# A change to a kernel

A Trainium2 kernel in Tile. Each change is traced through the code before it is run; then its result is given, and at the end why.

## The inputs

From the reference program:

~~~python
D_MODEL = 1024
BATCH = 1
SEQ = 2048
DEPTH = 2
N_MIXERS = 2
N_GLA = (DEPTH + 1) // N_MIXERS
N_RWKV = DEPTH // N_MIXERS
GLA_HEADS = 4
GLA_KEY_WIDTH = D_MODEL // 2
GLA_VAL_WIDTH = D_MODEL
GLA_DK = GLA_KEY_WIDTH // GLA_HEADS
GLA_DV = GLA_VAL_WIDTH // GLA_HEADS
GLA_GATE_RANK = 16
GLA_GATE_NORMALIZER = 16.0
GLA_CHUNK = 64
GLA_IN = 2 * GLA_KEY_WIDTH + 2 * GLA_VAL_WIDTH + GLA_GATE_RANK
RWKV_HEAD = 64
RWKV_WIDTH = D_MODEL
RWKV_HEADS = RWKV_WIDTH // RWKV_HEAD
RWKV_DECAY_RANK = 64
RWKV_ICLR_RANK = 64
RWKV_IN = 4 * RWKV_WIDTH + RWKV_DECAY_RANK + RWKV_ICLR_RANK
RMS_EPS = 1e-6
GN_EPS = 64e-5
kernel_name = "hybrid_gla_rwkv7_interleaved"
_first_inputs = setup_inputs
_narrow_inputs = setup_inputs
~~~

The reference program's inputs, by name, type and shape:

~~~text
x: float32 [1, 2048, 1024]
gla_pre_norm: float32 [1, 1024]
gla_w_in: float32 [1, 1024, 3088]
gla_w_alpha_up: float32 [1, 16, 512]
gla_b_alpha: float32 [1, 512]
gla_head_norm: float32 [1, 256]
gla_w_out: float32 [1, 1024, 1024]
gla_post_norm: float32 [1, 1024]
rwkv_pre_norm: float32 [1, 1024]
rwkv_w_in: float32 [1, 1024, 4224]
rwkv_mu: float32 [1, 4224]
rwkv_w0: float32 [1, 1024]
rwkv_w_decay_up: float32 [1, 64, 1024]
rwkv_a0: float32 [1, 1024]
rwkv_w_iclr_up: float32 [1, 64, 1024]
rwkv_k_k: float32 [1, 1024]
rwkv_k_a: float32 [1, 1024]
rwkv_r_k: float32 [1, 16, 64]
rwkv_ln_w: float32 [1, 1024]
rwkv_ln_b: float32 [1, 1024]
rwkv_w_out: float32 [1, 1024, 1024]
rwkv_post_norm: float32 [1, 1024]
~~~

## The kernel

This version passes the check below. Parts that the changes do not touch are left out, as marked.

~~~python
import math
from contextlib import ExitStack
import concourse.bass as bass
import concourse.tile as tile
from concourse import mybir
from concourse._compat import with_exitstack
F32 = mybir.dt.float32
F32R = mybir.dt.float32r
AF = mybir.ActivationFunctionType
ALU = mybir.AluOpType
PSUM = bass.MemoryType.PSUM
DRAM = bass.MemoryType.DRAM
P = 128
T = 2048
D = 1024
NK = D // P
HALF = 1024
NH = T // HALF
TB = 512
NTB = HALF // TB
C = 64
NC_ = TB // C
GH, GDK, GDV = 4, 128, 256
SC = 128
NS = TB // SC
NHP = 8
RMS_EPS = 1e-6
GN_EPS = 64e-5
KAPPA = math.exp(-0.5)
_INS = ["x", "gla_pre_norm", "gla_w_in", "gla_w_alpha_up", "gla_b_alpha", "gla_head_norm", "gla_w_out",
        "gla_post_norm", "rwkv_pre_norm", "rwkv_w_in", "rwkv_mu", "rwkv_w0", "rwkv_w_decay_up", "rwkv_a0",
        "rwkv_w_iclr_up", "rwkv_k_k", "rwkv_k_a", "rwkv_r_k", "rwkv_ln_w", "rwkv_ln_b", "rwkv_w_out",
        "rwkv_post_norm"]
_OUTS = [((1, T, D), "float32")]
class Trunk:
    def __init__(self, ctx, tc, ins, out):
        self.tc, self.nc, self.i, self.out = tc, tc.nc, ins, out
        self.sb = ctx.enter_context(tc.tile_pool(name="sb", bufs=1))
        self.pp = ctx.enter_context(tc.tile_pool(name="pp", bufs=1, space=PSUM))
        self.dr = ctx.enter_context(tc.tile_pool(name="dr", bufs=1, space=DRAM))
        self.n = 0
        self.last = {}
    BUFS = dict(R=4, ws=1, wh=2, wl=2, A=5, ra=3, ve=5, BK=5, bk=1, kx=3, rx=3, vx=2, sg=2, bv=2, ts=2, s=1, ce=1,
                a=1, kkx=1, sq=1, y=1, y2=1, AD=1, L=1, Tl=1, TD=1, TT=1, pp=1, wt=1, T=1, wa=1, up=2, st=4, cs=4, s1=8)
    PB = dict(pj=2, tp=2, x=1, ch=2, y=1)
    def t(self, tag, *shape, dt=F32):
        self.n += 1
        return self.sb.tile([P, *shape], dt, tag=tag, name=f"{tag}_{self.n}", bufs=self.BUFS[tag])
    def const(self, name, shape, dt=F32):
        return self.sb.tile(shape, dt, tag=name, name=name, bufs=1)
    def ps(self, tag, shape):
        self.n += 1
        return self.pp.tile(shape, F32, tag=tag, name=f"ps_{tag}_{self.n}", bufs=self.PB[tag])
    def mm(self, out, lhsT, rhs, start=True, stop=True):
        return self.nc.tensor.matmul(out, lhsT, rhs, start=start, stop=stop)
    def order(self, key, ins):
        prev = self.last.get(key)
        if prev is not None:
            self.tc.add_manual_dep(ins.ins, prev.ins.name,
                                   mybir.DependencyInfo(mybir.DependencyClass.NoSync, mybir.DependencyReason.DATA),
                                   reason="accumulation groups of one bank")
        self.last[key] = ins
    def mm3(self, out, lh, ll, rh, rl, nk, lsel, rsel, key=None, first=True, last=True):
        n = 3 * nk
        j = 0
        for k in range(nk):
            for a, b in ((lh, rh), (lh, rl), (ll, rh)):
                ins = self.mm(out, lsel(a, k), rsel(b, k), start=first and j == 0, stop=last and j == n - 1)
                if key is not None:
                    self.order(key, ins)
                j += 1
    def split(self, src, hi, lo):
        g = self.nc.gpsimd
        g.tensor_scalar(hi, src, 1.0, 0.0, op0=ALU.mult, op1=ALU.add)
        g.tensor_sub(lo, src, hi.bitcast(F32))
    def wblock(self, src, a, b):
        nc = self.nc
        w = a * b
        hi = self.t("wh", 1024, dt=F32R)
        lo = self.t("wl", 1024, dt=F32R)
        st = self.t("ws", 1024)[:, :w]
        nc.sync.dma_start(st.rearrange("p (k c) -> p k c", k=a), src.rearrange("(k p) c -> p k c", p=P))
        self.split(st, hi[:, :w], lo[:, :w])
        return (hi[:, :w].rearrange("p (k c) -> p k c", k=a), lo[:, :w].rearrange("p (k c) -> p k c", k=a))
    def setup(self):
        nc, i = self.nc, self.i
        g = nc.gpsimd
        nc.scalar.preload_act_table_set("natural_log_exp_and_others")
        ident = self.ident = self.const("ident", [P, P])
        g.memset(ident, 0.0)
        g.affine_select(out=ident, in_=ident, compare_op=ALU.not_equal, fill=1.0, base=0, pattern=[[-1, P]],
                        channel_multiplier=1)
        mk = self.mask = self.const("mask", [P, P])
        g.memset(mk, 1.0)
        for h in (0, 64):
            g.affine_select(out=mk[h:h + 64, 0:64], in_=mk[h:h + 64, 0:64], compare_op=ALU.is_gt, fill=0.0, base=0,
                            pattern=[[1, 64]], channel_multiplier=-1)
            g.affine_select(out=mk[h:h + 64, 64:128], in_=mk[h:h + 64, 64:128], compare_op=ALU.is_ge, fill=0.0,
                            base=0, pattern=[[1, 64]], channel_multiplier=-1)
        gm = self.gmask = self.t("AD", P)
# ... lines 101 to 117 left out
        X = mybir.AxisListType.X
# ... lines 119 to 128 left out
        rows = self.t("L", 1024)
# ... lines 130 to 157 left out
        self.x1 = [self.dr.tile([HALF, D], F32, tag=f"x1_{h}", name=f"x1_{h}", bufs=1) for h in range(NH)]
        self.h2 = [self.dr.tile([HALF, D], F32, tag=f"h2_{h}", name=f"h2_{h}", bufs=1) for h in range(NH)]
        self.ys = [[self.dr.tile([D, HALF], F32, tag=f"ys_{l}_{h}", name=f"ys_{l}_{h}", bufs=1) for h in range(NH)]
                   for l in range(2)]
    def rstd(self, ss, n):
        nc = self.nc
        w = ss.shape[1]
        u = self.t("s1", 8)
        nc.vector.tensor_scalar(u[:, 0:w], ss, 1.0 / n, RMS_EPS, op0=ALU.mult, op1=ALU.add)
        r = self.t("s1", 8)
        nc.gpsimd.tensor_tensor(r[:, 0:w], u[:, 0:w], self.nhalf.broadcast_to([P, w]), op=ALU.pow)
        return r[:, 0:w]
    def prenorm(self, src, gb, done):
        nc = self.nc
        hi = self.t("R", NK, TB, dt=F32R)
        lo = self.t("R", NK, TB, dt=F32R)
        done.append((hi, lo))
        n = 0
        for j in range(4):
            cols = slice(j * P, (j + 1) * P)
            xt = self.t(("bk", "L")[j % 2], D)
            nc.sync.dma_start(xt, src[cols, :])
            ss = self.t("s1", 8)
            nc.scalar.activation(lo[:, :, cols], xt.rearrange("p (k c) -> p k c", k=NK), AF.Square,
                                 accum_out=ss[:, 0:1])
            r = self.rstd(ss[:, 0:1], D)
            for kg in range(2):
                c2 = slice(kg * TB, (kg + 1) * TB)
                nc.vector.scalar_tensor_tensor(xt[:, c2], xt[:, c2], r, gb[kg], op0=ALU.mult, op1=ALU.mult)
            for kg in range(2):
                yield 0.2 + 0.1 * n
                tp = self.ps("tp", [P, 4, P])
                n += 1
# ... lines 191 to 195 left out
    def transposed(self, src, done):
        nc = self.nc
        n = 0
        for tb in range(NTB):
            hi = self.t("R", NK, TB, dt=F32R)
            lo = self.t("R", NK, TB, dt=F32R)
            for j in range(4):
                r0 = tb * TB + j * P
                xt = [self.t(t, TB) for t in ("kx", "rx")]
                for kg in range(2):
                    nc.sync.dma_start(xt[kg], src[r0:r0 + P, kg * TB:(kg + 1) * TB])
                for kg in range(2):
                    yield n / 16
                    n += 1
                    tp = self.ps("pj", [P, 4, P])
                    for k in range(4):
                        nc.tensor.transpose(tp[:, k, :], xt[kg][:, k * P:(k + 1) * P], self.ident)
                    o = hi[:, kg * 4:kg * 4 + 4, j * P:(j + 1) * P]
                    nc.scalar.copy(o, tp)
                    nc.vector.tensor_sub(lo[:, kg * 4:kg * 4 + 4, j * P:(j + 1) * P], tp, o.bitcast(F32))
            done.append((hi, lo))
    def outproj(self, ys, w, g, res, dst, g2=None, dst2=None):
        nc = self.nc
        gb = [self.t("ts", TB) for _ in range(2)]
        gb2 = [self.t("vx", TB) for _ in range(2)] if g2 is not None else None
        for v, t in ((g, gb), (g2, gb2)):
            for ch in range(2 if t else 0):
                nc.sync.dma_start(t[ch], v[0, ch * TB:(ch + 1) * TB].partition_broadcast(P))
        W = []
        for ch in range(2):
            rh = self.t("R", NK, TB, dt=F32R)
            rl = self.t("R", NK, TB, dt=F32R)
            for k in range(NK):
                st = self.t(("kx", "rx")[ch], TB)
                nc.sync.dma_start(st, w[k * P:(k + 1) * P, ch * TB:(ch + 1) * TB])
                nc.scalar.copy(rh[:, k, :], st)
                nc.vector.tensor_sub(rl[:, k, :], st, rh[:, k, :].bitcast(F32))
            W.append((rh, rl))
        c2 = lambda ch: slice(ch * TB, (ch + 1) * TB)
        for half in range(NH):
            for j in range(8):
                rows = slice(j * P, (j + 1) * P)
                lh, ll = self.wblock(ys[half][:, rows], NK, P)
                ss = self.t("s1", 8)
                py, o, xt = [], [], []
                for ch in range(2):
                    xt.append(self.t(("kx", "rx")[ch], TB))
                    nc.sync.dma_start(xt[ch], res[half][rows, c2(ch)])
                    py.append(self.ps(("pj", "tp")[ch], [P, TB]))
                    self.mm3(py[ch], lh, ll, *W[ch], NK, lambda a, k: a[:, k, :], lambda b, k: b[:, k, :])
                    o.append(self.t(("sq", "a")[ch], TB))
                    nc.scalar.activation(o[ch], py[ch], AF.Square, accum_out=ss[:, ch:ch + 1])
                nc.vector.tensor_add(ss[:, 2:3], ss[:, 0:1], ss[:, 1:2])
                r = self.rstd(ss[:, 2:3], D)
                for ch in range(2):
                    nc.vector.scalar_tensor_tensor(o[ch], py[ch], r, gb[ch], op0=ALU.mult, op1=ALU.mult)
                    nc.gpsimd.tensor_tensor(xt[ch], xt[ch], o[ch], op=ALU.add)
                    nc.sync.dma_start(dst[half][rows, c2(ch)], xt[ch])
                if g2 is None:
                    continue
                hs = [self.t(("kkx", "s")[ch], TB) for ch in range(2)]
                for ch in range(2):
                    nc.scalar.activation(hs[ch], xt[ch], AF.Square, accum_out=ss[:, 4 + ch:5 + ch])
                nc.vector.tensor_add(ss[:, 6:7], ss[:, 4:5], ss[:, 5:6])
                r = self.rstd(ss[:, 6:7], D)
                for ch in range(2):
                    nc.vector.scalar_tensor_tensor(hs[ch], xt[ch], r, gb2[ch], op0=ALU.mult, op1=ALU.mult)
                    nc.sync.dma_start(dst2[half][rows, c2(ch)], hs[ch])
    def sigmoid(self, o, src, bias=None):
        a = self.nc.scalar.activation
        if bias is None:
            a(o, src, AF.Exp, scale=-1.0)
        else:
            a(o, src, AF.Exp, scale=-1.0, bias=bias)
        a(o, o, AF.Ln, bias=self.one)
        a(o, o, AF.Exp, scale=-1.0)
    def gla(self):
        nc, i = self.nc, self.i
        w = i["gla_w_in"][0]
        gb = [self.t("bv", TB) for _ in range(2)]
        for kg in range(2):
            nc.sync.dma_start(gb[kg], i["gla_pre_norm"][0, kg * TB:(kg + 1) * TB].partition_broadcast(P))
        x = i["x"][0]
        hT = [[], []]
        pre = lambda half, tb: self.prenorm(x[half * HALF + tb * TB:half * HALF + (tb + 1) * TB, :], gb,
                                              hT[half])
        units = [(half, h, tbs) for half in range(NH)
                 for h, tbs in ((0, (0,)), (0, (1,)), (1, (0, 1)), (2, (0, 1)), (3, (0,)), (3, (1,)))]
        blocks, loaded = [], []
        for half, h, tbs in units:
            if h == 0:
                blocks.append((w[:, 3072:3088], NK, 16))
            o = (1024 + h * GDV, 1024 + h * GDV + P, h * P, 512 + h * P, 2048 + h * GDV, 2048 + h * GDV + P)
            blocks += [(w[:, c:c + P], NK, P) for c in o]
        def load():
            if blocks:
                loaded.append(self.wblock(*blocks.pop(0)))
        def take():
            load()
            return loaded.pop(0)
        load()
        self.merge(pre(0, 0))
        ads, prev = {}, []
        for u, (half, h, tbs) in enumerate(units):
            cur = []
            gens = [self.gla_rec(*p) for p in prev] + [self.gla_proj(u, half, h, tbs, hT[half], take, ads, cur)]
            if (h, tbs) == (0, (0,)):
                gens.append(pre(half, 1))
            if (h, tbs) == (3, (1,)) and half + 1 < NH:
                gens.append(pre(half + 1, 0))
            with self.tc.manual_schedule(engines={mybir.EngineType.PE}):
                self.merge(*gens)
            prev = [(half, h, tb, (k / len(tbs), 1 / len(tbs)), *c) for k, (tb, c) in enumerate(zip(tbs, cur))]
        self.merge(*(self.gla_rec(*p) for p in prev))
    def gla_proj(self, u, half, h, tbs, hT, take, ads, res):
# ... lines 311 to 313 left out
        def feat(pp, W, tb):
            nonlocal n
            for k in range(NK):
                yield n / tot
                n += 1
                for m, (a, b) in enumerate(((W[0], hT[tb][0]), (W[0], hT[tb][1]), (W[1], hT[tb][0]))):
                    self.mm(pp, a[:, k, :], b[:, k, :], start=k == 0 and m == 0, stop=k == NK - 1 and m == 2)
                if k == 2:
                    while late:
                        late.pop(0)()
        if h == 0:
            W = take()
# ... lines 326 to 366 left out
        for which in range(6):
            W = take()
# ... lines 369 to 377 left out
                    def tokmajor(vT=vT, v=o[2][:, :, b * P:(b + 1) * P]):
                        pt = self.ps("tp", [P, NS, SC])
                        for m in range(NS):
                            nc.tensor.transpose(pt[:, m, :], vT[:, m, :], self.ident)
                        nc.vector.tensor_copy(v, pt)
# ... lines 383 to 397 left out
    def gla_rec(self, half, h, tb, span, q, k, v, sg, f):
        nc = self.nc
        at = lambda p: span[0] + span[1] * p
        Q = self.Q[h]
# ... lines 402 to 414 left out
        nc.vector.tensor_mul(att[64:128, :, 64:128], pa[64:128, :, 64:128],
                             self.gmask[64:128, 64:128].unsqueeze(1).broadcast_to([64, NS, 64]))
        Qb = self.t("y2", 2, GDV)
        Qf = self.t("y", 2, GDV)
        Qn = Qb[:, 1, :]
        nc.gpsimd.tensor_scalar(Qn, Q, f[:, 4:5], 0.0, op0=ALU.mult, op1=ALU.add)
        og = [self.t("BK", 2, GDV) for _ in range(2)]
        ss = self.t("s1", 8)
        po = None
        for n in range(NS):
            yield at(0.22 + 0.15 * n)
            if n % 2 == 0:
                po = self.ps(("y", "x")[n // 2], [P, 2, GDV])
            key = po.tensor.name
            pS = self.ps("ch", [P, GDV])
            self.mm(pS, kt[:, n, :], v[:, n, :])
            self.order(key, self.mm(po[:, n % 2, :], att[:, n, :], v[:, n, :], stop=False))
            self.order(key, self.mm(po[:, n % 2, :], q[:, n, :], Qn, start=False))
            nc.gpsimd.tensor_scalar(Qf[:, n % 2, :], Qn, f[:, n:n + 1], 0.0, op0=ALU.mult, op1=ALU.add)
            Qn = Q if n == NS - 1 else Qb[:, n % 2, :]
            nc.vector.scalar_tensor_tensor(Qn, pS, f[:, n:n + 1], Qf[:, n % 2, :], op0=ALU.mult, op1=ALU.add)
            if n % 2 == 1:
# ... lines 437 to 440 left out
                for m in range(2):
                    nc.vector.tensor_scalar(o[:, m, :], po[:, m, :], r[:, m:m + 1], None, op0=ALU.mult)
        for b in range(2):
            yield at(0.9 + 0.05 * b)
            pt = self.ps("tp", [P, NS, SC])
            for n in range(NS):
                nc.tensor.transpose(pt[:, n, :], og[n // 2][:, n % 2, b * P:(b + 1) * P], self.ident)
            oT = self.t(("sq", "BK")[b], TB)
            nc.vector.scalar_tensor_tensor(oT, pt.rearrange("p a b -> p (a b)"), self.v["gh"][:, b:b + 1], sg[b],
                                           op0=ALU.mult, op1=ALU.mult)
            r0 = h * GDV + b * P
            nc.sync.dma_start(self.ys[0][half][r0:r0 + P, tb * TB:(tb + 1) * TB], oT)
    def shifted(self, pp, blk, o):
        nc = self.nc
        ts = self.t("ts", 520)
        cr = self.carr[:, blk:blk + 1]
        nc.scalar.activation(ts[:, 1:TB + 1], pp, AF.Copy, scale=self.v["mu"][:, blk:blk + 1])
        nc.gpsimd.tensor_scalar(ts[:, 0:1], cr, 1.0, 0.0, op0=ALU.mult, op1=ALU.add)
        nc.gpsimd.tensor_scalar(cr, ts[:, TB:TB + 1], 1.0, 0.0, op0=ALU.mult, op1=ALU.add)
        nc.vector.scalar_tensor_tensor(o, pp, self.v["omu"][:, blk:blk + 1], ts[:, 0:TB], op0=ALU.mult, op1=ALU.add)
    def projw(self, hT, W, blk, outs):
        wh, wl = W
        for tb in range(NTB):
            pp = self.ps("pj", [P, TB])
            n = 0
            for k in range(NK):
                for a, b in ((wh, hT[tb][0]), (wh, hT[tb][1]), (wl, hT[tb][0])):
                    if n % 4 == 0:
                        yield (tb + n / 24) / NTB
                    self.mm(pp, a[:, k, :], b[:, k, :], start=n == 0, stop=n == 3 * NK - 1)
                    n += 1
            self.shifted(pp, blk, outs[tb])
    def rwkv(self):
        nc, i = self.nc, self.i
        w = i["rwkv_w_in"][0]
        N = NHP * NTB
        off = dict(kx=8, rx=0, vx=16, sg=24, wa=32)
        hT, up, tiles, built, loaded = [[], []], {}, {}, {}, []
        blocks, fills = [], {}
        for half in range(NH):
            first = half * (N + 2) - 2
            fills[first] = [("wa", half, 0), ("kx", half, 0)]
            fills[first + 1] = [("rx", half, 0), ("vx", half, 0)]
            for hp in range(NHP):
                n = first + 2 + NTB * hp
                nx = hp + 1 < NHP
                fills[n] = [("kx", half, hp + 1), ("rx", half, hp + 1)] * nx
                fills[n + 1] = [("sg", half, hp)] + [("vx", half, hp + 1)] * nx
            fills[first + N].append(fills[first + N + 1].pop(0))
        for n in sorted(fills):
            blocks += fills[n]
        def load():
            if blocks:
                b = blocks.pop(0)
                blk = off[b[0]] + b[2]
                loaded.append((b, blk, self.wblock(w[:, blk * P:(blk + 1) * P], NK, P)))
        def fill(n):
            cnt = len(fills.get(n, ()))
            for b in range(cnt):
                key, blk, W = loaded.pop(0)
                load()
                name, half, hp = key
                if name == "wa":
                    wa = self.t("wa", HALF)
                    o = [wa[:, tb * TB:(tb + 1) * TB] for tb in range(NTB)]
                else:
                    o = [self.t(name, TB) for _ in range(NTB)]
                tiles[key] = o
                for p in self.projw(hT[half], W, blk, o):
                    yield (b + p) / cnt
                if name == "wa":
                    for tb in range(NTB):
                        z = o[tb][0:64, :]
                        nc.scalar.activation(z, z, AF.Exp, scale=-2.0)
                        nc.vector.tensor_scalar(z, z, 1.0, None, op0=ALU.add)
                        nc.vector.reciprocal(z, z)
                        nc.vector.tensor_scalar(z, z, 2.0, -1.0, op0=ALU.mult, op1=ALU.add)
        def where(n):
            half, m = divmod(n, N + 2)
            return (half, *divmod(m, NTB)) if half < NH and m < N else None
        def load_up(hp):
            up[hp] = self.t("up", P)
            nc.sync.dma_start(up[hp][0:64, :], i["rwkv_w_decay_up"][0, :, hp * P:(hp + 1) * P])
            nc.sync.dma_start(up[hp][64:128, :], i["rwkv_w_iclr_up"][0, :, hp * P:(hp + 1) * P])
        def build(n):
            half, hp, tb = where(n)
            k, r, v = (tiles[t, half, hp][tb] for t in ("kx", "rx", "vx"))
            if tb == 0:
                load_up((hp + 1) % NHP)
            built[n] = yield from self.rbuild(hp, tb, tiles["wa", half, 0][tb], up[hp], k, r, v)
        def solve(n):
            ra, A, BK, ve, bv, pc, AD = built[n]
            yield from self.rsolve(ra, A, BK, AD)
        def rec(n):
            half, hp, tb = where(n)
            ra, A, BK, ve, bv, pc, AD = built.pop(n)
            yield from self.rrec(half, hp, tb, tiles["sg", half, hp][tb], ra, A, BK, ve, bv, pc)
        self.merge(self.transposed(self.h2[0], hT[0]))
        load()
        load_up(0)
        for n in range(-2, NH * (N + 2)):
            with self.tc.manual_schedule(engines={mybir.EngineType.PE}):
                self.merge(*([rec(n - 2)] if n > 1 and where(n - 2) else []),
                           *([solve(n - 1)] if n > 0 and where(n - 1) else []),
                           *([build(n)] if n >= 0 and where(n) else []), fill(n),
                           *([self.transposed(self.h2[1], hT[1])] if n == N - 1 else []))
    def merge(self, *gens):
        act = [[next(g, None), j, g] for j, g in enumerate(gens)]
        while True:
            act = [a for a in act if a[0] is not None]
            if not act:
                return
            a = min(act, key=lambda a: (a[0], a[1]))
            a[0] = next(a[2], None)
    def rbuild(self, hp, tb, wa, up, kx, rx, vx):
        nc = self.nc
        act, dve, pool = nc.scalar, nc.vector, nc.gpsimd
        col = lambda n: self.v[n][:, hp:hp + 1]
        V3 = lambda a: a.rearrange("p (c t) -> p c t", c=NC_)
        f1 = lambda a: a.rearrange("p c t -> p (c t)")
        yield 0.0
        pw = self.ps("tp", [P, TB])
        self.mm(pw, up[0:64, :], wa[0:64, :])
        s = self.t("s", NC_, C + 1)
        pool.memset(s[:, :, 0:1], 0.0)
        self.sigmoid(s[:, :, 1:C + 1], V3(pw), col("nw0"))
        ce = self.t("ce", NC_, C + 1)
        dve.tensor_tensor_scan(f1(ce), self.m520, f1(s), 0.0, op0=ALU.mult, op1=ALU.add)
        em = V3(f1(s)[:, 0:TB])
        act.activation(em, ce[:, :, 1:C + 1], AF.Exp, scale=KAPPA)
        ep = ce
        act.activation(f1(ep), f1(ce), AF.Exp, scale=-KAPPA)
        pc = self.t("cs", 8)
        pool.tensor_scalar(pc, ep[:, :, C], 1.0, 0.0, op0=ALU.mult, op1=ALU.add)
        pa = self.ps("tp", [P, TB])
        self.mm(pa, up[64:128, :], wa[64:128, :])
        a = self.t("a", TB)
        self.sigmoid(a, pa, col("na0"))
        kkx = self.t("kkx", TB)
        pool.tensor_scalar(kkx, kx, col("kk"), 0.0, op0=ALU.mult, op1=ALU.add)
        sq = self.t("sq", TB)
        act.activation(sq, kkx, AF.Square)
        yield 0.1
        pn = self.ps("tp", [P, TB])
        self.mm(pn, self.bo, sq)
        act.activation(sq, pn, AF.Ln, scale=2.0 ** 30)
        act.activation(sq, sq, AF.Exp, scale=-0.5, bias=self.c15)
        dve.scalar_tensor_tensor(kkx, sq, 1e12, kkx, op0=ALU.min, op1=ALU.mult)
        ra = self.t("ra", NC_, 2 * C)
        pool.tensor_tensor(ra[:, :, 0:C], V3(kkx), ep[:, :, 0:C], op=ALU.mult)
        ae = sq
        pool.tensor_tensor(ae, a, f1(em), op=ALU.mult)
        bk = self.t("bk", NC_, 3 * C)
        dve.scalar_tensor_tensor(bk[:, :, 0:C], V3(kkx), -1.0, V3(ae), op0=ALU.mult, op1=ALU.mult)
        act.copy(bk[64:128, :, 2 * C:], bk[64:128, :, 0:C])
        pool.tensor_scalar(a, a, col("ka"), col("oka"), op0=ALU.mult, op1=ALU.add)
        pool.tensor_tensor(kx, kx, a, op=ALU.mult)
        dve.tensor_mul(bk[:, :, C:2 * C], V3(kx), em)
        dve.tensor_mul(ra[:, :, C:], V3(rx), ep[:, :, 1:C + 1])
        yield 0.3
        dve.scalar_tensor_tensor(rx, rx, col("rk"), kx, op0=ALU.mult, op1=ALU.mult)
        H = (slice(0, 64), slice(64, 128))
        pv = self.ps("tp", [P, NC_, C])
        for c in range(NC_):
            if c % 4 == 0:
                yield 0.56 + c * 0.01
            for h in range(2):
                self.mm(pv[H[1 - h], c, :], vx[H[h], c * C:(c + 1) * C], self.cen[H[h], :])
        ve = []
# ... lines 610 to 614 left out
        A = [self.t("A", 4, 2, 2 * C) for _ in range(2)]
        lh = (bk[H[0], :, 0:2 * C], bk[H[1], :, C:3 * C])
# ... lines 617 to 627 left out
        BK = [self.t("BK", 4, 2, C) for _ in range(2)]
# ... lines 629 to 640 left out
        bv = self.t("bv", TB)
        dve.tensor_mul(bv, pb, vx)
        AD = self.t("AD", 32, NC_)
# ... lines 644 to 649 left out
    def rsolve(self, ra, A, BK, AD):
        nc = self.nc
        act, dve, pool = nc.scalar, nc.vector, nc.gpsimd
        H = (slice(0, 64), slice(64, 128))
        yield 0.0
        L = self.t("L", 32, 32)
        dve.transpose(L, AD.unsqueeze(2).broadcast_to([P, 32, 4, NC_]))
        Lr = L.rearrange("p t (m r) -> p t m r", r=4)
        Tl = self.t("Tl", 32, 8)
        dve.tensor_scalar(Tl, Lr[:, :, :, 0], self.m4[:, 0:1], None, op0=ALU.mult)
        for r in range(1, 4):
            dve.scalar_tensor_tensor(Tl, Lr[:, :, :, r], self.m4[:, r:r + 1], Tl, op0=ALU.mult, op1=ALU.add)
        for s in range(1, 31):
            n, w = 31 - s, (s + 3) // 4
            u = self.t("pp", 72)[:, 0:n * w].rearrange("p (t m) -> p t m", t=n)
            dve.tensor_mul(u, L[:, s + 1:32, s:s + 1].broadcast_to([P, n, w]),
                           Tl[:, s:s + 1, 0:w].broadcast_to([P, n, w]))
            dve.tensor_add(Tl[:, s + 1:32, 0:w], Tl[:, s + 1:32, 0:w], u)
        TD = self.t("TD", NC_, 32)
        dve.transpose(TD.rearrange("p c (m r) -> p m r c", r=4), Tl.rearrange("p t m -> p m t"))
        pool.tensor_tensor(TD, TD, self.id32.unsqueeze(1).broadcast_to([P, NC_, 32]), op=ALU.add)
        TT = self.t("TT", NC_, 32)
        dve.transpose(TT.rearrange("p c j -> p (c j)"), TD.rearrange("p c j -> p (c j)"))
        yield 0.70
        pW = self.ps("x", [P, NC_, 32])
        for c in range(NC_):
            for h in range(2):
                a0, a1 = slice(64 * h, 64 * h + 32), slice(64 * h + 32, 64 * h + 64)
                self.mm(pW[a1, c, :], A[c // 4][a0, c % 4, h, 32:64], TD[a0, c, :])
        Wt = self.t("wt", NC_, 32)
        for h in range(2):
            a1 = slice(64 * h + 32, 64 * h + 64)
            act.copy(Wt[a1], pW[a1])
        Ti = self.t("T", NC_, C)
        pool.tensor_scalar(Ti[:, :, 0:32], TD, self.m01[:, 0:1], 0.0, op0=ALU.mult, op1=ALU.add)
        pool.tensor_scalar(Ti[:, :, 32:64], TD, self.m01[:, 1:2], 0.0, op0=ALU.mult, op1=ALU.add)
        yield 0.76
        pT = self.ps("x", [P, NC_, 32])
        for c in range(NC_):
            for h in range(2):
                a1 = slice(64 * h + 32, 64 * h + 64)
                self.mm(pT[a1, c, :], TT[a1, c, :], Wt[a1, c, :])
        for h in range(2):
            a1 = slice(64 * h + 32, 64 * h + 64)
            act.copy(Ti[a1, :, 0:32], pT[a1])
        for h in range(2):
            for cg in range(2):
                pool.tensor_scalar(A[cg][H[h], :, h, 0:C], ra[H[h], cg * 4:cg * 4 + 4, 0:C], 1.0, 0.0, op0=ALU.mult,
                                   op1=ALU.add)
        for cg in range(2):
            yield 0.83 + 0.07 * cg
            pX = self.ps("x", [P, 4, 2, C])
            for cc in range(4):
                c = cg * 4 + cc
                for h in range(2):
                    self.mm(pX[H[h], cc, 0, :], Ti[H[h], c, :], BK[cg][H[h], cc, h, :])
                    self.mm(pX[H[h], cc, 1, :], Ti[H[h], c, :], A[cg][H[h], cc, h, C:])
            for h in range(2):
                act.copy(BK[cg][H[h], :, h, :], pX[H[h], :, 0, :])
                act.copy(A[cg][H[h], :, h, C:], pX[H[h], :, 1, :])
    def rrec(self, half, hp, tb, g, ra, A, BK, ve, bv, pc):
        nc = self.nc
        act, dve, pool = nc.scalar, nc.vector, nc.gpsimd
        H = (slice(0, 64), slice(64, 128))
        col = lambda n: self.v[n][:, hp:hp + 1]
        yield 0.0
        S = self.S[:, hp, :]
        act.copy(ve[0][H[0], 0, 0, :], S[H[0]])
        act.copy(ve[0][H[1], 0, 1, :], S[H[1]])
        py = self.ps("y", [P, NC_, C])
        key = py.tensor.name
        for c in range(NC_):
            p_c = pc[:, c:c + 1]
            cg, cc = c // 4, c % 4
            yield 0.03 + c * 0.11
            pe = self.ps("ch", [P, C])
            for h in range(2):
                self.mm(pe[H[h]], A[cg][:, cc, h, 0:C], ve[cg][:, cc, h, :])
            act.copy(ve[cg][H[0], cc, 0, :], pe[H[0]])
            act.copy(ve[cg][H[1], cc, 1, :], pe[H[1]])
            yield 0.08 + c * 0.11
            pS = self.ps("ch", [P, C])
            for h in range(2):
                self.mm(pS[H[h]], BK[cg][:, cc, h, :], ve[cg][:, cc, h, :])
            sp = self.t("st", C)
            pool.tensor_scalar(sp, S, p_c, 0.0, op0=ALU.mult, op1=ALU.add)
            for h in range(2):
                self.order((key, h), self.mm(py[H[h], c, :], S[H[h]], ra[H[h], c, C:], stop=False))
                self.order((key, h), self.mm(py[H[h], c, :], ve[cg][:, cc, h, :], A[cg][:, cc, h, C:],
                                                  start=False))
            if c < NC_ - 1:
                for h in range(2):
                    dve.scalar_tensor_tensor(ve[(c + 1) // 4][H[h], (c + 1) % 4, h, :], pS[H[h]], p_c[H[h]], sp[H[h]], op0=ALU.mult,
                                             op1=ALU.add)
                Sn = self.t("st", C)
            else:
                Sn = self.S[:, hp, :]
            dve.scalar_tensor_tensor(Sn, pS, p_c, sp, op0=ALU.mult, op1=ALU.add)
            S = Sn
        y = self.t("y", TB)
        pyf = py.rearrange("p c t -> p (c t)")
        act.copy(y, pyf)
        y2 = self.t("y2", TB)
        act.activation(y2, pyf, AF.Square)
        yield 0.95
        pn = self.ps("ch", [P, TB])
        self.mm(pn, self.bo, y2)
        act.activation(y2, pn, AF.Ln, scale=1.0 / C, bias=self.geps)
        act.activation(y2, y2, AF.Exp, scale=-0.5)
        pool.tensor_tensor(y, y, y2, op=ALU.mult)
        dve.scalar_tensor_tensor(y, y, col("lw"), bv, op0=ALU.mult, op1=ALU.add)
        self.sigmoid(y2, g)
        pool.tensor_tensor(g, g, y2, op=ALU.mult)
        dve.scalar_tensor_tensor(y, y, col("lb"), g, op0=ALU.add, op1=ALU.mult)
        nc.sync.dma_start(self.ys[1][half][hp * P:(hp + 1) * P, tb * TB:(tb + 1) * TB], y)
@with_exitstack
def trunk_kernel(ctx: ExitStack, tc: tile.TileContext, ins: dict, out: bass.AP):
    k = Trunk(ctx, tc, ins, out)
    k.setup()
    rows = lambda a, h: a[0, h * HALF:(h + 1) * HALF, :]
    k.gla()
    both = lambda a: [rows(a, h) for h in range(NH)]
    k.outproj(k.ys[0], ins["gla_w_out"][0], ins["gla_post_norm"], both(ins["x"]), k.x1, ins["rwkv_pre_norm"], k.h2)
    k.rwkv()
    k.outproj(k.ys[1], ins["rwkv_w_out"][0], ins["rwkv_post_norm"], k.x1, both(out))
def kernel(**inputs):
    import numpy as _np
    import concourse.bacc as _bacc
    from concourse.bass_utils import run_bass_kernel_spmd as _run
    nc = _bacc.Bacc("TRN2", target_bir_lowering=False, num_devices=1)
    arrays, args = {}, {}
    for name in _INS:
        a = _np.ascontiguousarray(inputs[name])
        arrays[f"in_{name}_dram"] = a
        args[name] = nc.dram_tensor(f"in_{name}_dram", a.shape, mybir.dt.from_np(a.dtype), kind="ExternalInput").ap()
    shape, dtype = _OUTS[0]
    out = nc.dram_tensor("out_0_dram", shape, mybir.dt.from_np(_np.dtype(dtype)), kind="ExternalOutput").ap()
    with tile.TileContext(nc, schedule_with_timeline_sim=True) as tc:
        trunk_kernel(tc, args, out)
    r = _run(nc, [arrays], core_ids=[0])
    return r.results[0]["out_0_dram"]
~~~

## The check

Each version is built for the chip and then run in the instruction-level simulator with its race detector on. The run must end, and the outputs must be finite and agree with the reference within bounds. A version can fail by a data race, a semaphore race, a deadlock, NaN or inf, wrong values, a read of memory that it has not written, or a refusal by the build. The simulator fills memory that was never written with NaN and refuses most reads of bytes that still belong to an earlier tile. Tile gives a tile its slot at its first write; tiles of one tag take their slots in the order in which the code first writes them, while other ready work may be reordered; a deadlock over slots is found when the kernel is built. The race detector takes semaphore waits and drains, with what follows from them, as order. Queue order serves between TensorE's matmuls and transposes, except in the row-tile case below; on another engine it does not order a compute instruction's write after an earlier compute instruction's read, whatever the distance. It also counts as data races, when nothing orders them, two engines on one PSUM bank and 32-partition quadrant, reads included; two matmuls from different row tiles of one tiling mode into one bank and quadrant; and two Pool instructions in which different Q7 cores both read or both write the same 16 partitions, the cores being counted from each operand's start partition. A wait on an engine's compute instruction covers its earlier compute instructions. Most reads of SBUF or PSUM bytes last written under another tensor's name are refused, padding included.

## Change 1, to the kernel above

~~~diff
--- before.py
+++ after.py
@@ -40,7 +40,7 @@
         self.dr = ctx.enter_context(tc.tile_pool(name="dr", bufs=1, space=DRAM))
         self.n = 0
         self.last = {}
-    BUFS = dict(R=4, ws=1, wh=2, wl=2, A=5, ra=3, ve=5, BK=5, bk=1, kx=3, rx=3, vx=2, sg=2, bv=2, ts=2, s=1, ce=1,
+    BUFS = dict(R=4, ws=1, wh=2, wl=2, A=5, ra=3, ve=5, BK=5, bk=1, kx=3, rx=3, vx=2, sg=3, bv=2, ts=1, s=1, ce=1,
                 a=1, kkx=1, sq=1, y=1, y2=1, AD=1, L=1, Tl=1, TD=1, TT=1, pp=1, wt=1, T=1, wa=1, up=2, st=4, cs=4, s1=8)
     PB = dict(pj=2, tp=2, x=1, ch=2, y=1)
     def t(self, tag, *shape, dt=F32):
@@ -216,7 +216,8 @@
             done.append((hi, lo))
     def outproj(self, ys, w, g, res, dst, g2=None, dst2=None):
         nc = self.nc
-        gb = [self.t("ts", TB) for _ in range(2)]
+        gbt = self.t("bk", D)
+        gb = [gbt[:, ch * TB:(ch + 1) * TB] for ch in range(2)]
         gb2 = [self.t("vx", TB) for _ in range(2)] if g2 is not None else None
         for v, t in ((g, gb), (g2, gb2)):
             for ch in range(2 if t else 0):
@@ -232,17 +233,27 @@
                 nc.vector.tensor_sub(rl[:, k, :], st, rh[:, k, :].bitcast(F32))
             W.append((rh, rl))
         c2 = lambda ch: slice(ch * TB, (ch + 1) * TB)
+        nxt = None
         for half in range(NH):
             for j in range(8):
                 rows = slice(j * P, (j + 1) * P)
-                lh, ll = self.wblock(ys[half][:, rows], NK, P)
+                if nxt is None:
+                    nxt = self.wblock(ys[half][:, rows], NK, P)
+                lh, ll = nxt
+                nxt = None
+                if j < 7:
+                    nxt = self.wblock(ys[half][:, (j + 1) * P:(j + 2) * P], NK, P)
                 ss = self.t("s1", 8)
                 py, o, xt = [], [], []
                 for ch in range(2):
                     xt.append(self.t(("kx", "rx")[ch], TB))
                     nc.sync.dma_start(xt[ch], res[half][rows, c2(ch)])
                     py.append(self.ps(("pj", "tp")[ch], [P, TB]))
-                    self.mm3(py[ch], lh, ll, *W[ch], NK, lambda a, k: a[:, k, :], lambda b, k: b[:, k, :])
+                    for k in range(NK):
+                        if k % 2 == 0:
+                            yield
+                        for m, (a, b) in enumerate(((lh, W[ch][0]), (lh, W[ch][1]), (ll, W[ch][0]))):
+                            self.mm(py[ch], a[:, k, :], b[:, k, :], start=k == 0 and m == 0, stop=k == NK - 1 and m == 2)
                     o.append(self.t(("sq", "a")[ch], TB))
                     nc.scalar.activation(o[ch], py[ch], AF.Square, accum_out=ss[:, ch:ch + 1])
                 nc.vector.tensor_add(ss[:, 2:3], ss[:, 0:1], ss[:, 1:2])
@@ -465,59 +476,60 @@
             n = 0
             for k in range(NK):
                 for a, b in ((wh, hT[tb][0]), (wh, hT[tb][1]), (wl, hT[tb][0])):
-                    if n % 4 == 0:
-                        yield (tb + n / 24) / NTB
+                    if n % 6 == 0:
+                        yield
                     self.mm(pp, a[:, k, :], b[:, k, :], start=n == 0, stop=n == 3 * NK - 1)
                     n += 1
             self.shifted(pp, blk, outs[tb])
-    def rwkv(self):
+    def rwkv(self, out):
         nc, i = self.nc, self.i
         w = i["rwkv_w_in"][0]
         N = NHP * NTB
         off = dict(kx=8, rx=0, vx=16, sg=24, wa=32)
         hT, up, tiles, built, loaded = [[], []], {}, {}, {}, []
-        blocks, fills = [], {}
+        blocks = []
         for half in range(NH):
-            first = half * (N + 2) - 2
-            fills[first] = [("wa", half, 0), ("kx", half, 0)]
-            fills[first + 1] = [("rx", half, 0), ("vx", half, 0)]
+            blocks += [(n, half, 0) for n in ("wa", "kx", "rx", "vx")]
             for hp in range(NHP):
-                n = first + 2 + NTB * hp
                 nx = hp + 1 < NHP
-                fills[n] = [("kx", half, hp + 1), ("rx", half, hp + 1)] * nx
-                fills[n + 1] = [("sg", half, hp)] + [("vx", half, hp + 1)] * nx
-            fills[first + N].append(fills[first + N + 1].pop(0))
-        for n in sorted(fills):
-            blocks += fills[n]
+                blocks += [("kx", half, hp + 1), ("rx", half, hp + 1)] * nx + [("sg", half, hp)]
+                blocks += [("vx", half, hp + 1)] * nx
         def load():
             if blocks:
                 b = blocks.pop(0)
                 blk = off[b[0]] + b[2]
                 loaded.append((b, blk, self.wblock(w[:, blk * P:(blk + 1) * P], NK, P)))
-        def fill(n):
-            cnt = len(fills.get(n, ()))
-            for b in range(cnt):
-                key, blk, W = loaded.pop(0)
-                load()
-                name, half, hp = key
-                if name == "wa":
-                    wa = self.t("wa", HALF)
-                    o = [wa[:, tb * TB:(tb + 1) * TB] for tb in range(NTB)]
-                else:
-                    o = [self.t(name, TB) for _ in range(NTB)]
-                tiles[key] = o
-                for p in self.projw(hT[half], W, blk, o):
-                    yield (b + p) / cnt
-                if name == "wa":
-                    for tb in range(NTB):
-                        z = o[tb][0:64, :]
-                        nc.scalar.activation(z, z, AF.Exp, scale=-2.0)
-                        nc.vector.tensor_scalar(z, z, 1.0, None, op0=ALU.add)
-                        nc.vector.reciprocal(z, z)
-                        nc.vector.tensor_scalar(z, z, 2.0, -1.0, op0=ALU.mult, op1=ALU.add)
+        def stream():
+            load()
+            for half in range(NH):
+                yield from self.transposed(self.h2[half], hT[half])
+                for _ in range(4 + 4 * NHP - 3):
+                    key, blk, W = loaded.pop(0)
+                    load()
+                    name, _, hp = key
+                    if name == "wa":
+                        wa = self.t("wa", HALF)
+                        o = [wa[:, tb * TB:(tb + 1) * TB] for tb in range(NTB)]
+                    else:
+                        o = [self.t(name, TB) for _ in range(NTB)]
+                    tiles[key] = o
+                    yield from self.projw(hT[half], W, blk, o)
+                    if name == "wa":
+                        for tb in range(NTB):
+                            z = o[tb][0:64, :]
+                            nc.scalar.activation(z, z, AF.Exp, scale=-2.0)
+                            nc.vector.tensor_scalar(z, z, 1.0, None, op0=ALU.add)
+                            nc.vector.reciprocal(z, z)
+                            nc.vector.tensor_scalar(z, z, 2.0, -1.0, op0=ALU.mult, op1=ALU.add)
+            yield from out
+        filler = stream()
+        def fill(cnt, start):
+            for c in range(cnt):
+                yield start + (1 - start) * c / cnt
+                next(filler, None)
         def where(n):
-            half, m = divmod(n, N + 2)
-            return (half, *divmod(m, NTB)) if half < NH and m < N else None
+            half, m = divmod(n, N + 1)
+            return (half, *divmod(m, NTB)) if 0 <= half < NH and m < N else None
         def load_up(hp):
             up[hp] = self.t("up", P)
             nc.sync.dma_start(up[hp][0:64, :], i["rwkv_w_decay_up"][0, :, hp * P:(hp + 1) * P])
@@ -533,24 +545,32 @@
             yield from self.rsolve(ra, A, BK, AD)
         def rec(n):
             half, hp, tb = where(n)
-            ra, A, BK, ve, bv, pc, AD = built.pop(n)
-            yield from self.rrec(half, hp, tb, tiles["sg", half, hp][tb], ra, A, BK, ve, bv, pc)
-        self.merge(self.transposed(self.h2[0], hT[0]))
-        load()
+            ra, A, BK, ve, bv, pc, AD = built[n]
+            built[n] = yield from self.rrec(hp, ra, A, BK, ve, pc)
+            built[n] += (bv,)
+        def post(n):
+            half, hp, tb = where(n)
+            yield from self.rpost(half, hp, tb, tiles["sg", half, hp][tb], *built.pop(n))
         load_up(0)
-        for n in range(-2, NH * (N + 2)):
+        for _ in range(16 + 4 * 8 + 1):
+            next(filler)
+        last = NH * (N + 1)
+        some = {N - 2: (8, 0), N - 1: (24, 0.4), N: (24, 0), last - 3: (8, 0), last - 2: (8, 0.5), last - 1: (20, 0),
+                last: (32, 0), last + 1: (8, 0)}
+        for n in range(last + 2):
             with self.tc.manual_schedule(engines={mybir.EngineType.PE}):
-                self.merge(*([rec(n - 2)] if n > 1 and where(n - 2) else []),
-                           *([solve(n - 1)] if n > 0 and where(n - 1) else []),
-                           *([build(n)] if n >= 0 and where(n) else []), fill(n),
-                           *([self.transposed(self.h2[1], hT[1])] if n == N - 1 else []))
+                self.merge(*(g(n - d) for d, g in ((3, post), (2, rec), (1, solve), (0, build)) if where(n - d)),
+                           fill(*some.get(n, (16, 0))))
+        for _ in filler:
+            pass
+    SLOTS = 16
     def merge(self, *gens):
         act = [[next(g, None), j, g] for j, g in enumerate(gens)]
         while True:
             act = [a for a in act if a[0] is not None]
             if not act:
                 return
-            a = min(act, key=lambda a: (a[0], a[1]))
+            a = min(act, key=lambda a: (int(a[0] * self.SLOTS + 1e-6), a[1]))
             a[0] = next(a[2], None)
     def rbuild(self, hp, tb, wa, up, kx, rx, vx):
         nc = self.nc
@@ -707,7 +727,7 @@
             for h in range(2):
                 act.copy(BK[cg][H[h], :, h, :], pX[H[h], :, 0, :])
                 act.copy(A[cg][H[h], :, h, C:], pX[H[h], :, 1, :])
-    def rrec(self, half, hp, tb, g, ra, A, BK, ve, bv, pc):
+    def rrec(self, hp, ra, A, BK, ve, pc):
         nc = self.nc
         act, dve, pool = nc.scalar, nc.vector, nc.gpsimd
         H = (slice(0, 64), slice(64, 128))
@@ -721,13 +741,13 @@
         for c in range(NC_):
             p_c = pc[:, c:c + 1]
             cg, cc = c // 4, c % 4
-            yield 0.03 + c * 0.11
+            yield c / 8
             pe = self.ps("ch", [P, C])
             for h in range(2):
                 self.mm(pe[H[h]], A[cg][:, cc, h, 0:C], ve[cg][:, cc, h, :])
             act.copy(ve[cg][H[0], cc, 0, :], pe[H[0]])
             act.copy(ve[cg][H[1], cc, 1, :], pe[H[1]])
-            yield 0.08 + c * 0.11
+            yield (c + 0.5) / 8
             pS = self.ps("ch", [P, C])
             for h in range(2):
                 self.mm(pS[H[h]], BK[cg][:, cc, h, :], ve[cg][:, cc, h, :])
@@ -751,7 +771,12 @@
         act.copy(y, pyf)
         y2 = self.t("y2", TB)
         act.activation(y2, pyf, AF.Square)
-        yield 0.95
+        return y, y2
+    def rpost(self, half, hp, tb, g, y, y2, bv):
+        nc = self.nc
+        act, dve, pool = nc.scalar, nc.vector, nc.gpsimd
+        col = lambda n: self.v[n][:, hp:hp + 1]
+        yield 0.07
         pn = self.ps("ch", [P, TB])
         self.mm(pn, self.bo, y2)
         act.activation(y2, pn, AF.Ln, scale=1.0 / C, bias=self.geps)
@@ -769,9 +794,10 @@
     rows = lambda a, h: a[0, h * HALF:(h + 1) * HALF, :]
     k.gla()
     both = lambda a: [rows(a, h) for h in range(NH)]
-    k.outproj(k.ys[0], ins["gla_w_out"][0], ins["gla_post_norm"], both(ins["x"]), k.x1, ins["rwkv_pre_norm"], k.h2)
-    k.rwkv()
-    k.outproj(k.ys[1], ins["rwkv_w_out"][0], ins["rwkv_post_norm"], k.x1, both(out))
+    for _ in k.outproj(k.ys[0], ins["gla_w_out"][0], ins["gla_post_norm"], both(ins["x"]), k.x1, ins["rwkv_pre_norm"],
+                       k.h2):
+        pass
+    k.rwkv(k.outproj(k.ys[1], ins["rwkv_w_out"][0], ins["rwkv_post_norm"], k.x1, both(out)))
 def kernel(**inputs):
     import numpy as _np
     import concourse.bacc as _bacc
~~~

### Trace

1. Hunks in order.
 - `BUFS`: `sg` 2 to 3, `ts` 2 to 1.
 - `outproj` gain: one `bk` tile of 1024 floats (tag `bk`, 1 buffer) replaces two `ts` tiles.
 - `outproj` loop: `wblock` fetched one j ahead inside a half (`wh`, `wl`, `ws`); `mm3` inlined with a `yield` every second k (PSUM `pj`, `tp`).
 - `projw`: a yield every 6 matmuls.
 - `rwkv`: `fills` replaced by a generator `stream()` (tags `R`, `kx`, `rx`, `vx`, `sg`, `wa`, PSUM `pj`) that ends in `yield from out`; the half spacing becomes N+1; `some` sets the step counts.
 - `merge`: positions quantised to 16 slots.
 - `rrec` split into `rrec` and `rpost` (tags `y`, `y2`, PSUM `ch`).
 - `trunk_kernel`: the first `outproj` is drained at once; the second is handed to `rwkv`.

2. Space. `sg` gains one tile of 512 floats and `ts` loses one of 520, so growth is about nil. `gbt` needs 4 KiB in a `bk` slot sized for 8×192 floats, 6 KiB. The legality of `gb[ch]` is unchanged: a [P, 512] SBUF operand. This closes on `bk = self.t("bk", NC_, 3 * C)`.

3. `rrec` returns `(y, y2)`, then `built[n] += (bv,)` makes `(y, y2, bv)`, which matches the `rpost(..., g, y, y2, bv)` signature. For n-d negative, `divmod(-1, 17)` is (-1, 16) and `0 <= half` rejects it. N=16, so `last`=34: half 0 is n=0..15, half 1 is n=17..32, and `post(32)` falls at n=35, the last trip of `range(36)`. No index is lost.

4. Yields of the stream per half. `transposed` gives 2·4·2 = 16. Blocks per half: 4 + 7·4 + 1 = 33, which is `4 + 4 * NHP - 3`. Each `projw` yields at n=0, 6, 12, 18 for two tb: 8. One half is 16 + 264 = 280, two halves 560. `outproj` adds 2·8·2·4 = 128.

5. Steps taken by `next(filler)`. Prelude: 16+32+1 = 49, which completes wa, kx, rx, vx of head pair 0, so `build(0)` has its inputs. Trips 0 to 13 add 224 (273), trip 14 adds 8 (281), trip 15 adds 24 (305), trip 16 adds 24 (329), trips 17 to 30 add 224 (553), trip 31 adds 8 (561), trip 32 adds 8 (569), trip 33 adds 20 (589), trip 34 adds 32 (621), trip 35 adds 8 (629). Each `next` number k stops at yield k.

6. Does `sg` with 3 slots hold? `sg` of pair 1 is written in trip 3 at steps 101 and 105 (c=3 and c=7). The second needs the slot of pair 0, tb 0, read by `post(0)` in trip 3 at 0.07, slot 1 of the merge. That precedes c=7. At the end of half 0, the pair-7 tb-1 tile (step 281, trip 14) needs the pair-6 tb-0 slot, read by `post(12)` in trip 15 slot 1. The waiting `shifted` keeps one `pj` bank, and the next filler matmul (step 282) comes at start 0.4, slot 6, after the `pn` matmul of `post(12)`. The PE order therefore does not close a cycle. Holds.

7. Half change. Step 281 opens `transposed(self.h2[1], ...)`. Its `R` tiles need half 0's four to be free; the last readers are the matmuls of the pair-7 `sg` block, which end in that same step. `wa` of half 1 is first written at step 301 in trip 15, from merge slot 6 on; `build(15)` issues its two reads of the old `wa` in its first chunk, slot 0. After trip 16 the count is 329 = 281+48, the same position relative to the half as 49, so `build(17)` has its inputs. Holds.

8. Where does `out` start? Yield 560 is the last of the stream's own blocks, so step 561 leaves `projw`, runs the final `shifted`, and enters `yield from out`. Step 561 is the last of trip 31's eight (c=7, 7/8, merge slot 14). It runs `outproj` down to its first yield: `gbt = self.t("bk", D)`, then the DMAs `nc.sync.dma_start(t[ch], v[0, ...].partition_broadcast(P))` into both halves of `gbt`, the 16 weight loads, two `wblock`s and the first `xt`.

9. Is every build finished by then? Trip 31 has `build(31)`; `where(32)` is (1, 7, 1), so trip 32 still runs `build(32)`, and it contains `bk = self.t("bk", NC_, 3 * C)` followed by `dve.scalar_tensor_tensor(bk[:, :, 0:C], ...)`. Thus on tag `bk`, one buffer, the code-order sequence of first writes is: `bk` of build 31, `gbt`, `bk` of build 32. Tiles of a tag take slots in that order, so `gbt` receives the slot when build 31's readers end, and `bk` of build 32 must wait until `gbt` is released.

10. When is `gbt` released? Its readers are `scalar_tensor_tensor(o[ch], py[ch], r, gb[ch], ...)` for every j of both halves. The last is half 1, j=7. Those `py` come from `wblock(ys[half][:, ...])`, that is `self.ys[1][1]`, stored by `rpost`. The j=4..7 columns of half 1 hold tb=1, and the pair-7 rows there are stored by `post(32)`. `post(32)` consumes `rec(32)`, which consumes `BK`, `A` and `ra` of `build(32)`, which cannot proceed past its write of `bk`. The cycle is: `bk` of build 32 waits for the release of `gbt`; the release waits for the last `outproj` rows; these wait for build 32.

11. Could reordering escape it? Other ready work may move, but first writes of one tag stay in code order, and the DMA into `gbt` depends on nothing later than build 31. With `bk=1` there is no second slot. PE adds a second tie: inside one trip's `manual_schedule` its order is the code order, and trip 32's `outproj` matmuls from merge slot 10 on stand behind build 32's first PE work on `bk`. The left-out lines of `rbuild` cannot alter the position of the printed `bk` write relative to trip 31, since trip 31's merge drains before trip 32 begins. The cycle stands.

12. Remaining places. Reads of `ys` ahead of their stores: `outproj` half 1 begins 64 yields after 561, that is at yield 625. Step 625 reads half-1 columns for j=0 and j=1 in trip 35; tb=0 rows of pair 7 come from `post(31)` in trip 34, so they are stored earlier in code. j=4 is first fetched when j=3 begins, yield 649, after the loop. Order is right there. The `nxt` reset at j=7 keeps halves apart. The first `outproj` is drained before `rwkv`, so its `gbt` is released before build 0 and causes no cycle.

13. Weighing. The slot counts for `sg`, the `R` handover, `wa` and the `ys` read order close. The one fault found is certain on every schedule: the single `bk` slot given to a long-lived `gbt` one trip before `build(32)` wants it. The forecast is a deadlock over slots, expected to be found when the kernel is built.

Verdict before the run: it deadlocks (chance of passing: 4 in 100).

### Result

The version deadlocked.

~~~text
DeadlockException: Deadlock detected!
Tile kx_5269_27233 (needed by I-27234, InstDMACopy from kernel.py::250) is waiting for a slot of tag 'kx' of pool 'sb' (bufs=3); all of that tag's slots are held by kx_4721_24578, kx_5088_26402, kx_5209_26983.
Tile ws_5267_27228 (needed by I-27229, InstDMACopy from kernel.py::82) is waiting for a slot of tag 'ws' of pool 'sb' (bufs=1); all of that tag's slots are held by ws_5207_26978.
Tile wh_5205_26976 (needed by I-26980, InstTensorScalarPtr from kernel.py::74) is waiting for a slot of tag 'wh' of pool 'sb' (bufs=2); all of that tag's slots are held by wh_5081_26389, wh_5084_26395.
Tile rx_5277_27285 (needed by I-27286, InstDMACopy from kernel.py::250) is waiting for a slot of tag 'rx' of pool 'sb' (bufs=3); all of that tag's slots are held by rx_4795_24881, rx_5181_26791, rx_5253_27155.
Tile bk_5147_26601 (needed by I-26602, InstTensorScalarPtr from kernel.py::614) is waiting for a slot of tag 'bk' of pool 'sb' (bufs=1); all of that tag's slots are held by bk_5060_26318.
If the tiles on a line above must be live at the same time, raise bufs= for their tag or give some of them another tag.
  line 813, in kernel: with tile.TileContext(nc, schedule_with_timeline_sim=True) as tc:
~~~

## Trying a fix

Steps 8 to 10 found it: `bk_5147_26601` is build 32's `bk`, and the only slot is held by `bk_5060_26318`, the second `gbt`. The repair must put that gain after build 32's `bk`; changing the counts in `some` costs no SBUF.

~~~diff
--- before.py
+++ after.py
@@ -556,5 +556,5 @@
             next(filler)
         last = NH * (N + 1)
-        some = {N - 2: (8, 0), N - 1: (24, 0.4), N: (24, 0), last - 3: (8, 0), last - 2: (8, 0.5), last - 1: (20, 0),
+        some = {N - 2: (8, 0), N - 1: (24, 0.4), N: (24, 0), last - 3: (7, 0), last - 2: (4, 0.5), last - 1: (24, 0),
                 last: (32, 0), last + 1: (8, 0)}
         for n in range(last + 2):
~~~

Step 561 moves to trip 32, merge slot 8, after build 32 writes `bk` in slot 1. `gbt` then waits only for that build's readers. Four steps there keep `outproj` off `tp` until trip 33, so no bank held for the gain blocks those readers. Trip 35 ends at step 628, still before the j=4 fetch at 649. Left-out `rbuild` lines and hidden races or slot cycles remain the risk; passing is likely. Chance of passing: 82 in 100.

The patched version passed the check.

The pass bears out steps 8 to 10 and cures the fault: `gbt` is now written after the last build's `bk`. Trips 31 and 32 make five filler calls fewer and trip 33 makes four more. The counts were not run separately, nor was the patched version run on a chip. "The repair must put that gain after build 32's `bk`" is too strong: a second slot or another tag, space allowing, also breaks that cycle.

## Why change 1 failed

Tiles of one tag take slots in the order of their first writes, which is the stated rule of Tile. With one slot, a tile must therefore not depend, for its release, on any tile of that tag that is first written later. Before the change, `gb` lay in two `ts` tiles and the second `outproj` was called only after `rwkv` had ended, so no build wrote after it.

On a chip. The build stops while the instructions are being ordered, so no program exists and nothing reaches a chip.

The trace in hindsight. The forecast of the trace was right, and steps 8 to 10 decided it.

The counts (49, 281, 329, 561, 625, 649) recompute. The failing run did not settle the closings on `sg`, `R`, `wa` and the `ys` order. The patched version passed with these in place, though its calls from trip 31 to trip 35 fall elsewhere. Step 10 rests in part on left-out lines of `rbuild`: that `A` and `BK` are made from `bk` is not printed beyond `lh`. The message itself shows the later `bk` waiting for the slot that `gbt` holds.

To carry over. When a tile that lives through a whole phase moves to a tag with one slot, and that phase is interleaved with another user of the tag, count the trip of its first write and check that the other user makes no later first write that its release depends on.
